# A change to a kernel

A Trainium2 kernel in raw Bass. Each change is traced through the code before it is run; then its result is given, and at the end why.

## The inputs

From the reference program:

~~~python
D_MODEL = 1024
BATCH = 1
SEQ = 512
DEPTH = 2
DEC_BATCH = 8
DEC_SEQ = 1
PAST_LEN = 4096
PAGE_SIZE = 128
GDN_HEADS = D_MODEL // 128
GDN_DK = 128
GDN_DV = 128
GDN_DIM = GDN_HEADS * GDN_DK
CONV_W = 4
GDN_CHUNK = 64
GDN_IN = 4 * GDN_DIM + 2 * GDN_HEADS
MLA_HEADS = D_MODEL // 128
Q_LORA = D_MODEL // 2
KV_LORA = D_MODEL // 4
NOPE_DIM = 128
ROPE_DIM = 64
QK_DIM = NOPE_DIM + ROPE_DIM
V_DIM = 128
MLA_IN = Q_LORA + KV_LORA + ROPE_DIM
ROPE_THETA = 10000.0
ATTN_BLOCK = 128
SOFTMAX_SCALE = QK_DIM ** -0.5
PEER_HEADS = 8
N_KEYS = 128
N_EXPERTS = N_KEYS * N_KEYS
PEER_TOPK = 16
PEER_QDIM = 256
PEER_HALF = PEER_QDIM // 2
PEER_BLOCK = 128
EPS = 1e-6
N_GDN = (DEPTH + 1) // 2
N_MLA = DEPTH // 2
kernel_name = 'hybrid_gdn_mla_peer_step'
~~~

The reference program's inputs, by name, type and shape:

~~~text
x_prompt: float32 [1, 512, 1024]
x_sample: float32 [8, 1, 1024]
cache_latent: float32 [1, 320, 128, 256]
cache_krope: float32 [1, 320, 128, 64]
cache_kscale: float32 [1, 320, 128, 8]
page_table: int32 [8, 32]
state_ssm: float32 [1, 8, 8, 128, 128]
state_conv: float32 [1, 8, 3, 3072]
norm_mix: float32 [2, 1024]
norm_ffn: float32 [2, 1024]
gdn_w_in: float32 [1, 1024, 4112]
gdn_conv_w: float32 [1, 4, 3072]
gdn_a_log: float32 [1, 8]
gdn_dt_bias: float32 [1, 8]
gdn_out_norm: float32 [1, 128]
gdn_w_out: float32 [1, 1024, 1024]
mla_w_in: float32 [1, 1024, 832]
mla_cq_norm: float32 [1, 512]
mla_ckv_norm: float32 [1, 256]
mla_w_uq: float32 [1, 512, 1536]
mla_q_norm: float32 [1, 192]
mla_k_norm: float32 [1, 192]
mla_w_uk: float32 [1, 256, 8, 128]
mla_w_uv: float32 [1, 256, 8, 128]
mla_w_out: float32 [1, 1024, 1024]
peer_w_q: float32 [2, 1024, 2048]
peer_sub_keys: float32 [2, 8, 2, 128, 128]
peer_u: float32 [2, 16384, 1024]
peer_v: float32 [2, 16384, 1024]
~~~

## The kernel

This version passes the check below. Parts that the changes do not touch are left out, as marked.

~~~python
from contextlib import ExitStack
import concourse.bass as bass
from concourse import mybir
ALU = mybir.AluOpType
ACT = mybir.ActivationFunctionType
AX = mybir.AxisListType
F32 = mybir.dt.float32
U32 = mybir.dt.uint32
ds = bass.ds
P = 128
D = 1024
KD = D // P
SEQ = 512
NT = SEQ // P
NS = 8
ROWS = SEQ + NS
H = 8
HD = 128
# ... lines 19 to 28 left out
TOPK = 16
# ... lines 30 to 33 left out
RING = 8
# ... lines 35 to 37 left out
def after(eng, *waits):
    for sem, value in waits:
        if not isinstance(value, int) or value > 0:
            eng.wait_ge(sem, value)
# ... lines 42 to 47 left out
apart = Apart()
class Core:
    def __init__(self, nc, ctx, ins, outs):
        self.nc, self.ctx, self.i, self.o = nc, ctx, ins, outs
        self.n = 0
        self.phase = 0
        apart.idle = nc.alloc_semaphore("idle")
        self.x = self.sbuf(ctx, "x", [P, NT, D])
        self.xs = self.sbuf(ctx, "xs", [NS, D])
# ... lines 57 to 60 left out
    def sbuf(self, ctx, name, shape, dtype=F32):
# ... lines 62 to 68 left out
        self.core, self.per = core, per
# ... lines 70 to 73 left out
    def at(self, name, i, k):
        return self.sems[name], i * self.per[name] + k
# ... lines 76 to 83 left out
def norm(core, gain, xn, xns, xnT):
    nc = core.nc
    T = NT + 1
    with Marks(core, "norm", gain=16, sum=T, root=T, inv=2 * T, row=T, turned=2 * T, copied=T, copied2=T) as s, ExitStack() as ctx:
        g = core.sbuf(ctx, "gain", [P, D])
        junk = core.sbuf(ctx, "junk", [P, D])
        stat = core.sbuf(ctx, "stat", [P, 3, NT + 1])
        bank = [core.psum(ctx, "turn", [P, 4, P]) for _ in range(4)]
        def normed(t):
            return xn[:, t, :] if t < NT else xns[:, :]
        with nc.Block() as block:
            @block.sync
            def _(sp):
                sp.dma_start(g[:, :], gain.to_broadcast([P, D])).then_inc(s["gain"], 16)
            @block.scalar
            def _(act):
                for t in range(NT + 3):
# ... lines 101 to 109 left out
                    if t >= 2:
                        n = rows_of(core, t - 2)[1]
                        act.wait_ge(s["turned"], 2 * (t - 2) + 1)
                        act.activation(xnT[:, 0:4, P * (t - 2):P * (t - 2) + n], bank[2 * (t % 2)][:, :, :n], ACT.Copy).then_inc(s["copied"], 1)
            @block.vector
            def _(dve):
                for t in range(NT + 2):
                    if t <= NT:
                        x, n = rows_of(core, t)
                        dve.wait_ge(s["sum"], t + 1)
                        dve.tensor_scalar(stat[:n, 1, t:t + 1], stat[:n, 0, t:t + 1], 1.0 / D, EPS, ALU.mult, ALU.add).then_inc(s["inv"], 1)
# ... lines 121 to 126 left out
                    if t:
                        n = rows_of(core, t - 1)[1]
                        dve.wait_ge(s["turned"], 2 * (t - 1) + 2)
                        dve.tensor_copy(xnT[:, 4:8, P * (t - 1):P * (t - 1) + n], bank[2 * ((t - 1) % 2) + 1][:, :, :n]).then_inc(s["copied2"], 1)
# ... lines 131 to 147 left out
def gdn_in(core, xnT, F, Fs, taps, ba):
    nc = core.nc
    W = 4
    NC, PAD = KINDS * H, CW - 1
    PART = ROWS // 2
    with Marks(core, "gdn", **{f"landed{w}": 16 for w in range(W)}, small=48, made=1, raw=1, sraw=1, kept=1, conved=1, silu=1,
               sconv=1, stored=32, bas=1, bac=2, zero=3) as s, ExitStack() as ctx:
        landed = [s[f"landed{w}"] for w in range(W)]
# ... lines 156 to 166 left out
        with nc.Block() as block:
            @block.sync
            def _(sp):
# ... lines 170 to 172 left out
                for c in range(W):
                    sp.dma_start(w[:, c, :, :], core.i["w_gdn"][c]).then_inc(landed[c], 16)
                with sp.Fori(1, NC // W) as i:
                    for c in range(W):
                        after(sp, (made, i * W + (c - W + 1)))
                        sp.dma_start(w[:, c, :, :], core.i["w_gdn"][ds(i * W + c, 1), :, :, :].rearrange("o p k n -> (o p) k n")).then_inc(landed[c], 16)
# ... lines 179 to 184 left out
            def _(pe):
                pe.wait_ge(small, 48)
                for t in range(NT + 1):
                    n = P if t < NT else NS
                    for k in range(KD):
                        last = pe.matmul(pba[:n, t, :], xnT[:, k, P * t:P * t + n], wba[:, k, :], start=k == 0, stop=k == KD - 1)
                last.then_inc(bas, 1)
                with pe.Fori(0, NC // W) as i:
                    for c in range(W):
                        after(pe, (landed[c], (i + 1) * 16), (raw, i * W + max(c - 1, 0)))
                        for k in range(KD):
                            for r in range(2):
                                last = pe.matmul(acc[c % 2][:, r, :], w[:, c, k, :], xnT[:, k, PART * r:PART * r + PART], start=k == 0, stop=k == KD - 1)
# ... lines 198 to 249 left out
def gdn_gate(core, ba, cols, srep, gout):
    nc = core.nc
    N = NT * H
    with Marks(core, "gate", inp=32, step=17, acts=6, summed=2) as s, ExitStack() as ctx:
# ... lines 254 to 325 left out
def gdn_norm(core, F, cols):
    nc = core.nc
    B = 4
    with Marks(core, "norms", square=1, summed=1, root=1, inv=2) as s, ExitStack() as ctx:
# ... lines 330 to 354 left out
def gdn_seq(core, F, cols, gout):
# ... lines 356 to 364 left out
    with Marks(core, "seq", rowed=8, staged=2, summed=2, diff=4, decay=4, masks=4, normed=6, signed=2,
# ... lines 366 to 368 left out
               gated=2) as s, ExitStack() as ctx:
# ... lines 370 to 377 left out
        S = two("S", (P, NT + 1, P))
        st = two("st", (P, 3, NT))
        pA, pB, pC, pD = ([core.psum(ctx, n, [P, NT, P]) for _ in range(2)] for n in ("pA", "pB", "pC", "pD"))
        at = s.at
        with nc.Block() as block:
# ... lines 383 to 404 left out
            def _(act):
                with act.Fori(0, H // 2) as i:
                    for a in range(2):
                        h = 2 * i + a
                        apart(act, at("turned", i, 0))
# ... lines 410 to 555 left out
def gdn_dec(core, Fs, srep, gout, os):
    nc = core.nc
    G, N = 4, H * NS
    with Marks(core, "dec", square=3, sums=2, root=2, prep=7, staged=4, landed0=16, landed1=16, u_made=2, tmp=6,
               o_made=2, o_out=2, stored=32, post=6) as s, ExitStack() as ctx:
        at = s.at
# ... lines 562 to 578 left out
        with nc.Block() as block:
            @block.sync
            def _(sp):
                def states(i, a):
                    sp.dma_start(S0[a][:, :, :], core.i["state_ssm"][ds((2 * i + a) * G, G), :, :].rearrange("j k v -> k j v")).then_inc(s[f"landed{a}"], 16)
# ... lines 584 to 596 left out
            def _(act):
# ... lines 598 to 601 left out
                with act.Fori(0, N // G // 2) as i:
                    for a in range(2):
                        apart(act, at("u_made", i, 0))
# ... lines 605 to 614 left out
            def _(pe):
# ... lines 616 to 618 left out
                with pe.Fori(0, N // G // 2) as i:
                    for a in range(2):
                        after(pe, (s[f"landed{a}"], i * 16 + 16), at("staged", i, 2 * a + 2), at("tmp", i, 0))
# ... lines 622 to 659 left out
def out_proj(core, rows, weight):
    nc = core.nc
    HALF = D // 2
    B = 4
    with Marks(core, "out", landed0=16, landed1=16, made=1, added=1) as s, ExitStack() as ctx:
        w = core.sbuf(ctx, "w", [P, KD, D])
        bank = [core.psum(ctx, "bank", [P, HALF]) for _ in range(B)]
        with nc.Block() as block:
            @block.sync
            def _(sp):
                for c in range(2):
                    sp.dma_start(w[:, :, HALF * c:HALF * c + HALF], weight.rearrange("(k p) n -> p k n", p=P)[:, :, HALF * c:HALF * c + HALF]).then_inc(s[f"landed{c}"], 16)
            @block.tensor
            def _(pe):
                for c in range(2):
                    pe.wait_ge(s[f"landed{c}"], 16)
# ... lines 676 to 692 left out
GRP_C = 4
# ... lines 694 to 712 left out
        self.pick = sb(ctx, "pick", [n, 2, TOPK])
        self.low = sb(ctx, "low", [n, 1])
        self.e = sb(ctx, "e", [n, TOPK])
        self.z = sb(ctx, "z", [n, 2])
def top_k(dve, s, name, v, k, scores, counting, index, half):
    n = k.n
    done = [TOP_HALF * half]
    def step(ins):
        ins.then_inc(s[name], 1)
        done[0] += 1
    def then(ins):
        step(ins)
        apart(dve, s.at(name, v, done[0]))
    def best(lots):
        for values, numbers, data, rest in lots:
            last = dve.max(values[:, 0:8], data)
            (then if data is lots[-1][2] else step)(last)
        for values, numbers, data, rest in lots:
            step(dve.max_index(numbers[:, 0:8], values[:, 0:8], data))
        for values, numbers, data, rest in lots:
            last = dve.match_replace(rest, values[:, 0:8], data, -3.0e38)
            (then if data is lots[-1][2] else step)(last)
        for values, numbers, data, rest in lots:
            last = dve.max(values[:, 8:16], rest)
            (then if data is lots[-1][2] else step)(last)
        for values, numbers, data, rest in lots:
            last = dve.max_index(numbers[:, 8:16], values[:, 8:16], rest)
            (then if data is lots[-1][2] else step)(last)
    def wide(col):
        return col.rearrange("p (a o) -> p a o", o=1).to_broadcast([n, TOPK, TOPK])
    if half == 0:
        best([(k.sv[:, p, :], k.si[:, p, :], scores[:n, p, :], k.rest[:, p, :]) for p in range(2)])
        assert done[0] == TOP_HALF, done[0]
        return
    step(dve.tensor_copy(k.sif[:, :, :], k.si[:, :, :]))
    then(dve.tensor_tensor(k.cand[:, :, :], wide(k.sv[:, 0, :]), k.sv[:, 1:2, :].to_broadcast([n, TOPK, TOPK]), ALU.add))
    best([(k.tv[:, :], k.ti[:, :], k.cand[:, :, :].rearrange("p a b -> p (a b)"), k.crest[:, :, :].rearrange("p a b -> p (a b)"))])
    step(dve.tensor_scalar(k.low[:, :], k.tv[:, 0:1], -1.0, None, ALU.mult))
    assert done[0] == TOP_LOW
    step(dve.tensor_scalar(k.tab[:, 0, :], k.ti[:, :], 4, None, ALU.logical_shift_right))
    then(dve.tensor_scalar(k.tab[:, 1, :], k.ti[:, :], TOPK - 1, None, ALU.bitwise_and))
    then(dve.tensor_copy(k.tabf[:, :, :], k.tab[:, :, :]))
    for p in range(2):
        last = dve.tensor_tensor(k.hit[:, p, :, :], wide(k.tabf[:, p, :]),
                                 counting[:n, :].rearrange("p (o b) -> p o b", o=1).to_broadcast([n, TOPK, TOPK]), ALU.is_equal)
        (then if p else step)(last)
    for p in range(2):
        last = dve.tensor_tensor(k.hit[:, p, :, :], k.hit[:, p, :, :], k.sif[:, p:p + 1, :].to_broadcast([n, TOPK, TOPK]), ALU.mult)
        (then if p else step)(last)
# ... lines 762 to 768 stand in the diff
    UNITS = NT * H
# ... lines 770 to 776 stand in the diff
        sk = core.sbuf(ctx, "sk", [P, 2 * H, NK])
        counting = core.sbuf(ctx, "counting", [P, TOPK])
        same = core.sbuf(ctx, "same", [P, NS, NS])
        ring = core.sbuf(ctx, "ring", [P, RING, 2 * D])
        k = TopK(core, ctx, P)
        idx = [core.sbuf(ctx, "idx", [P, TOPK], U32) for _ in range(2)]
        gate = core.sbuf(ctx, "gate", [P, TOPK])
        gated = [core.sbuf(ctx, "gated", [P, TOPK, P]) for _ in range(2)]
        hs = [core.sbuf(ctx, "hs", [P, TOPK]) for _ in range(2)]
        hg = [core.sbuf(ctx, "hg", [P, TOPK]) for _ in range(2)]
        diag = core.sbuf(ctx, "diag", [P, RING, P])
        ks = TopK(core, ctx, NS)
        sidx = core.sbuf(ctx, "sidx", [NS, H * TOPK])
        sgate = core.sbuf(ctx, "sgate", [NS, H * TOPK])
        sidxT = core.sbuf(ctx, "sidxT", [P, NS], U32)
        sgateT = core.sbuf(ctx, "sgateT", [P, NS])
        shs = core.sbuf(ctx, "shs", [P, 3, NS])
        sac = core.sbuf(ctx, "sac", [P, NS, NS])
        pS = core.psum(ctx, "pS", [P, 2, NK])
        pT = core.psum(ctx, "pT", [P, 2, NK])
        pq = core.psum(ctx, "pq", [P, SEQ])
        pqs = core.psum(ctx, "pqs", [P, NS])
        po = [core.psum(ctx, "po", [P, D]) for _ in range(2)]
        def turns(eng, head):
            head(0, True, False)
            with eng.Fori(1, H - 1) as h:
                head(h, False, False)
            head(H - 1, False, True)
        with nc.Block() as block:
            @block.sync
            def _(sp):
                for p in range(2):
                    sp.dma_start(w[:, p, :, :], weight[p]).then_inc(s[f"w{p}"], 16)
                sp.dma_start(sk[:, :, :], keys).then_inc(s["inp"], 16)
                sp.dma_start(counting[:, :], core.i["counting"]).then_inc(s["inp"], 16)
                sp.dma_start(same[:, :, :], core.i["same"]).then_inc(s["inp"], 16)
                with sp.Fori(1, H) as h:
                    for p in range(2):
                        after(sp, at("q_made", h - 1, p + 1))
# ... lines 816 to 836 stand in the diff
                    after(act, at("q_made", h, p + 1))
                    if not isinstance(h, int) or h:
                        after(act, at("scored", NT * h - 1, 1), at("sscored", h, 0))
                    act.activation(q[:, p, start:SEQ], pq[:, start:], ACT.Copy).then_inc(s["q_out"], 1)
                    act.activation(q[:, p, SEQ:], pqs[:, :], ACT.Copy).then_inc(s["q_out"], 1)
                def weigh(v):
                    after(act, at("top", v, TOP_LOW), at("gate", v, 0))
                    act.activation(k.e[:, :], k.tv[:, :], ACT.Exp, bias=k.low[:, 0:1], accum_out=k.z[:, 0:1]).then_inc(s["exped"], 1)
                for p in range(2):
                    after(act, (s["q_first"], p + 1))
                    act.activation(q[:, p, 0:P], po[p][:, 0:P], ACT.Copy).then_inc(s["first_out"], 1)
                for p in range(2):
                    queries(0, p, P)
                weigh(0)
                def head(h, first, last):
                    for t in range(NT):
                        u, a = NT * h + t, t % 2
                        if t == 2 and not last:
                            queries(h + 1, 0)
                        for g in range(GRPS):
                            after(act, at("dot", u, GRP_C * (g + 1)))
                            act.activation(hg[a][:, GRP_C * g:GRP_C * g + GRP_C], hs[a][:, GRP_C * g:GRP_C * g + GRP_C], ACT.Gelu).then_inc(s["gelu"], 1)
                            after(act, at("gelu", u, g + 1), at("spread", u, 1))
                            for c in range(GRP_C * g, GRP_C * g + GRP_C):
                                if c == RING or c == 0:
                                    after(act, at("pv", u, c - RING + GRP_C) if c or t or not first else (s["pv"], 0))
                                act.activation(diag[:, c % RING, :], gated[a][:, c, :], ACT.Copy, scale=hg[a][:, c:c + 1]).then_inc(s["diag"], 1)
                            if g == WEIGH_G and not (last and t == NT - 1):
                                weigh(u + 1)
                            if g == WEIGH_G and t == 2:
                                after(act, at("stop", h, TOP_LOW), at("sgate", h, 0))
                                act.activation(ks.e[:, :], ks.tv[:, :], ACT.Exp, bias=ks.low[:, 0:1], accum_out=ks.z[:, 0:1]).then_inc(s["sexped"], 1)
                        if t == 2 and not last:
                            queries(h + 1, 1)
                turns(act, head)
                act.wait_ge(s["sdot"], NS)
                act.activation(shs[:, 1, :], shs[:, 0, :], ACT.Gelu).then_inc(s["sgelu"], 1)
            @block.vector
            def _(dve):
                def weighed(v, b):
                    after(dve, at("exped", v, 1))
                    dve.reciprocal(k.z[:, 1:2], k.z[:, 0:1]).then_inc(s["gate"], 1)
                    after(dve, at("gate", v, 1))
                    dve.tensor_scalar(gate[:, :], k.e[:, :], k.z[:, 1:2], None, ALU.mult).then_inc(s["gate"], 1)
                    after(dve, at("gate", v, 2))
                    dve.tensor_tensor(gated[b][:, :, :], core.const[:, C_ID:C_ID + 1, :].to_broadcast([P, TOPK, P]),
                                      gate[:, :].rearrange("p (c o) -> p c o", o=1).to_broadcast([P, TOPK, P]), ALU.mult).then_inc(s["spread"], 1)
                def retrieve(v, b, half):
                    if half == 0:
                        apart(dve, at("scored", v, 1), at("exped", v, 0))
                    top_k(dve, s, "top", v, k, pS, counting, idx[b][:, :], half)
                dve.wait_ge(s["inp"], 48)
                retrieve(0, 0, 0)
                retrieve(0, 0, 1)
                weighed(0, 0)
                def add(u, t):
                    after(dve, at("pv", u, TOPK))
                    dve.tensor_tensor(core.x[:, t, :], po[t % 2][:, :], core.x[:, t, :], ALU.add).then_inc(s["added"], 1)
                def head(h, first, last):
                    for t in range(NT):
                        u, a = NT * h + t, t % 2
                        more = not (last and t == NT - 1)
                        for c in range(TOPK):
                            after(dve, at(f"landed{c % RING}", u, 16 * (c // RING + 1)))
                            dve.scalar_tensor_tensor(ring[:, c % RING, 0:D], ring[:, c % RING, 0:D], 1.0, xn[:, t, :],
                                                     ALU.mult, ALU.mult, accum_out=hs[a][:, c:c + 1]).then_inc(s["dot"], 1)
                            if c == 3 and not more:
                                dve.wait_ge(s["flip"], 1)
                                dve.tensor_copy(sidxT[:, :], pT[:, 0, 0:NS]).then_inc(s["flipped"], 1)
                                dve.tensor_copy(sgateT[:, :], pT[:, 1, 0:NS]).then_inc(s["flipped"], 1)
                            if c == 3 and more:
                                retrieve(u + 1, 1 - a, 0)
                            if c == 7 and more:
                                retrieve(u + 1, 1 - a, 1)
                            if c == 11:
                                if t or not first:
                                    add(u - 1, (t - 1) % NT)
                                if more:
                                    weighed(u + 1, 1 - a)
                            if c == 13 and t == 0:
                                apart(dve, at("sscored", h, 1), at("sexped", h, 0))
# ... lines 918 to 924 left out
                                dve.tensor_scalar(part(sgate, h, TOPK), ks.e[:, :], ks.z[:, 1:2], None, ALU.mult).then_inc(s["sgate"], 1)
                turns(dve, head)
                add(UNITS - 1, NT - 1)
                for b in range(NS):
                    dve.wait_ge(s["rowed"], b + 1)
                    dve.wait_ge(s[f"landed{b}"], 32 * UNITS + 16)
                    dve.scalar_tensor_tensor(ring[:, b, 0:D], ring[:, b, 0:D], 1.0, po[b % 2][:, :], ALU.mult, ALU.mult,
                                             accum_out=shs[:, 0, b:b + 1]).then_inc(s["sdot"], 1)
                dve.wait_ge(s["sgelu"], 1)
                dve.wait_ge(s["flipped"], 2)
                dve.tensor_tensor(shs[:, 2, :], shs[:, 1, :], sgateT[:, :], ALU.mult).then_inc(s["sact"], 1)
                dve.wait_ge(s["sact"], 1)
                dve.tensor_tensor(sac[:, :, :], same[:, :, :], shs[:, 2, :].rearrange("p (b o) -> p b o", o=1).to_broadcast([P, NS, NS]), ALU.mult).then_inc(s["sact"], 1)
                dve.wait_ge(s["spv"], 1)
                dve.tensor_tensor(core.xs[:, :], po[0][:NS, :], core.xs[:, :], ALU.add).then_inc(s["sadded"], 1)
            @block.tensor
            def _(pe):
                def queries(h, p, k0, k1, start=0):
                    if k0 == 0:
                        after(pe, at(f"w{p}", h, 16), at("q_out", h, 2 * p))
                    for j in range(k0, k1):
                        pe.matmul(pq[:, start:], w[:, p, j, :], xnT[:, j, start:SEQ], start=j == 0, stop=j == KD - 1)
                        last = pe.matmul(pqs[:, :], w[:, p, j, :], xnT[:, j, SEQ:ROWS], start=j == 0, stop=j == KD - 1)
                    if k1 == KD:
                        last.then_inc(s["q_made"], 1)
                def score(v, h, t):
                    after(pe, at("q_out", h, 4) if not isinstance(v, int) or v else (s["first_out"], 2), at("top", v, 0))
                    for p in range(2):
                        last = pe.matmul(pS[:, p, :], q[:, p, P * t:P * t + P], sk[:, :, :].rearrange("p s n -> p (s n)")[:, ds(h * (2 * NK) + p * NK, NK)], start=True, stop=True)
                    last.then_inc(s["scored"], 1)
                for p in range(2):
                    pe.wait_ge(s[f"w{p}"], 16)
                    for j in range(KD):
                        last = pe.matmul(po[p][:, 0:P], w[:, p, j, :], xnT[:, j, 0:P], start=j == 0, stop=j == KD - 1)
                    last.then_inc(s["q_first"], 1)
                pe.wait_ge(s["inp"], 48)
                score(0, 0, 0)
                for p in range(2):
                    queries(0, p, 0, KD, P)
                def head(h, first, last_head):
                    for t in range(NT):
                        u, a = NT * h + t, t % 2
                        if t < NT - 1:
                            score(u + 1, h, t + 1)
                        elif not last_head:
                            score(u + 1, h + 1, 0)
                        if t >= 2 or not first:
                            after(pe, at("added", u - 1, 0))
                        if last_head and t == NT - 1:
                            pe.wait_ge(s["sgate"], 2 * H)
# ... lines 975 to 981 stand in the diff
                            last.then_inc(s["pv"], 1)
                            if c == 1 and t == 0:
                                apart(pe, at("stop", h, 0))
                                for p in range(2):
                                    last = pe.matmul(pT[:NS, p, :], q[:, p, SEQ:], sk[:, :, :].rearrange("p s n -> p (s n)")[:, ds(h * (2 * NK) + p * NK, NK)], start=True, stop=True)
                                last.then_inc(s["sscored"], 1)
                            if t == 1 and c % 4 == 3 and not last_head:
                                queries(h + 1, 0, c // 2 - 1, c // 2 + 1)
                            if t == 2 and 3 <= c < 11 and not last_head:
                                queries(h + 1, 1, c - 3, c - 2)
                turns(pe, head)
                pe.wait_ge(s["added"], UNITS)
                for b in range(NS):
                    if b >= 2:
                        pe.wait_ge(s["sdot"], b - 1)
                    for e in range(2):
                        last = pe.matmul(po[b % 2][:, HALF * e:HALF * e + HALF], core.const[:NS, C_ID, b:b + 1].to_broadcast([NS, P]),
# ... lines 999 to 1004 stand in the diff
                last.then_inc(s["spv"], 1)
SCALE = QK ** -0.5
def turned_by(x, cos, sin, t1, t2, rope):
    def half(a, j):
        return a[:, :, j:j + 1, :]
    return [lambda dve: dve.tensor_tensor(t1, x, cos, ALU.mult),
            lambda dve: dve.tensor_tensor(half(t2, 0), half(x, 1), half(sin, 0), ALU.mult),
            lambda dve: dve.tensor_tensor(half(t2, 1), half(x, 0), half(sin, 1), ALU.mult),
            lambda dve: dve.tensor_tensor(rope, t1, t2, ALU.add)]
def mla_in(core, xnT, lat, kr, cqT, ckvT, krTs, cos, sin):
    nc = core.nc
    T = NT + 1
    HR = RD // 2
    with Marks(core, "min", w_q=16, w_k=16, gain=64, proj=1, square=2, mean=1, root=1, inv=1, normed=2, rope=4, turned=1, copied=3,
               stored=32) as s, ExitStack() as ctx:
        at = s.at
        w = core.sbuf(ctx, "w", [P, KD, MIN])
        gq = core.sbuf(ctx, "gq", [P, QL])
        gk = core.sbuf(ctx, "gk", [P, KL])
        junk = core.sbuf(ctx, "junk", [P, QL + KL])
        st = core.sbuf(ctx, "st", [P, T, 3, 2])
        cq = core.sbuf(ctx, "cq", [P, T, QL])
        t1 = core.sbuf(ctx, "t1", [P, T, RD])
        t2 = core.sbuf(ctx, "t2", [P, T, RD])
        pq = [core.psum(ctx, "pq", [P, QL]) for _ in range(2)]
        pk = [core.psum(ctx, "pk", [P, KL + RD]) for _ in range(2)]
        pt = core.psum(ctx, "pt", [P, 4, P])
        pu = core.psum(ctx, "pu", [P, 3, P])
        with nc.Block() as block:
            @block.sync
            def _(sp):
                wd = core.i["w_mla_in"].rearrange("(k p) n -> p k n", p=P)
                sp.dma_start(w[:, :, 0:QL], wd[:, :, 0:QL]).then_inc(s["w_q"], 16)
                sp.dma_start(w[:, :, QL:], wd[:, :, QL:]).then_inc(s["w_k"], 16)
                sp.dma_start(gq[:, :], core.i["g_cq"].to_broadcast([P, QL])).then_inc(s["gain"], 16)
                sp.dma_start(gk[:, :], core.i["g_ckv"].to_broadcast([P, KL])).then_inc(s["gain"], 16)
                sp.dma_start(cos[:, :, :], core.i["cos"]).then_inc(s["gain"], 16)
                sp.dma_start(sin[:, :, :], core.i["sin"]).then_inc(s["gain"], 16)
                sp.wait_ge(s["normed"], 2 * T)
                sp.wait_ge(s["rope"], 4 * T)
                for name, tile in (("lat", lat), ("kr", kr)):
                    sp.dma_start(core.o[name + "_p"].rearrange("(t p) r -> p t r", p=P), tile[:, 0:NT, :]).then_inc(s["stored"], 16)
                    sp.dma_start(core.o[name + "_s"], tile[:NS, NT, :]).then_inc(s["stored"], 16)
                sp.wait_ge(s["stored"], 64)
            @block.tensor
            def _(pe):
                pe.wait_ge(s["w_q"], 16)
                for t in range(T + 1):
                    if t < T:
# ... lines 1054 to 1056 left out
                        for k in range(KD):
                            pe.matmul(pq[t % 2][:n, :], xnT[:, k, P * t:P * t + n], w[:, k, 0:QL], start=k == 0, stop=k == KD - 1)
                        after(pe, (s["w_k"], 16))
                        for k in range(KD):
                            last = pe.matmul(pk[t % 2][:n, :], xnT[:, k, P * t:P * t + n], w[:, k, QL:], start=k == 0, stop=k == KD - 1)
# ... lines 1062 to 1115 left out
def mla_qkv(core, lat, kr, cqT, ckvT, cos, sin, q, kn, kr8, v, ksc, wuv):
# ... lines 1117 to 1119 left out
    with Marks(core, "qkv", w_k=16, w_v=16, w_q=16, gain=32, gains=1, q_made=1, q_out=1, k_made=1, v_made=1, v_out=1, k_square=2, q_square=1, rope=4, stat=11,
               root=2, k_out=3, q_done=2, stored=32) as s, ExitStack() as ctx:
        at = s.at
# ... lines 1123 to 1134 left out
        pv = core.psum(ctx, "pv", [P, H, HD])
        with nc.Block() as block:
# ... lines 1137 to 1148 left out
            def _(pe):
                for t in range(T):
# ... lines 1151 to 1156 left out
                    if t < NT:
                        after(pe, at("v_out", t, 0), (s["w_v"], 16))
                        project(pv[:, :, :].rearrange("p h d -> p (h d)"), 2, ckvT, wuv, H * HD).then_inc(s["v_made"], 1)
# ... lines 1160 to 1164 left out
            def _(act):
                for t in range(T):
                    n = P if t < NT else NS
                    if t < NT:
                        after(act, at("v_made", t, 1))
                        act.activation(v[:n, t, :, :], pv[:n, :, :], ACT.Copy).then_inc(s["v_out"], 1)
# ... lines 1171 to 1230 left out
def mla_seq(core, q, kn, kr8, v, oT):
    nc = core.nc
    with Marks(core, "att", q_staged=4, k_staged=6, q_turned=2, k_turned=2, q_copied=4, k_copied=4, scored=2 * NT, low=2 * NT, exped=2 * NT,
               inv=2 * NT, p_done=2 * NT, p_turned=2 * NT, p_even=NT, p_odd=NT, summed=2, out=2) as s, ExitStack() as ctx:
        at = s.at
# ... lines 1236 to 1246 left out
        with nc.Block() as block:
# ... lines 1248 to 1255 left out
            def _(act):
                with act.Fori(0, H // 2) as i:
                    for a in range(2):
                        apart(act, at("q_turned", i, 0))
# ... lines 1260 to 1275 left out
                    for a in range(2):
                        apart(act, at("summed", i, a + 1))
# ... lines 1278 to 1336 left out
def mla_dec(core, q, ckvT, krTs, ksc, wuv, os):
# ... lines 1338 to 1344 left out
    with Marks(core, "pag", inp=96, step=17, turned=1, lat_made=1, self_made=1,
               idx=2, lc0=16, lc1=16, lr0=16, lr1=16, lk0=16, lk1=16,
               flip=2 * NG, half0=2 * NG, half1=2 * NG, keyr=2 * NG, dotted=2 * NG, lined=2 * NG, staged=4, scored=2, soft0=10, soft1=10, maxed=2, spread=2, exped=4,
               pv=2, v_out=2, v_turned=2, o=6, final=1) as s, ExitStack() as ctx:
        at = s.at
# ... lines 1350 to 1353 left out
        idx = [core.sbuf(ctx, "idx", [P, 1], U32) for _ in range(2)]
# ... lines 1355 to 1370 left out
        S = [core.sbuf(ctx, "S", [P, PER, H]) for _ in range(2)]
# ... lines 1372 to 1391 left out
        with nc.Block() as block:
# ... lines 1393 to 1400 left out
            def _(pool):
                def gather(a, *lots):
                    for dst, src, name in lots:
                        pool.indirect_dma_start(out=flat(dst[a]), out_offset=None, in_=core.i[src],
                                                in_offset=bass.IndirectOffsetOnAxis(ap=idx[a][:, 0:1], axis=0)).then_inc(s[f"{name}{a}"], 16)
                latents, keys, factors = (c, "cache_latent", "lc"), (kr, "cache_krope", "lr"), (ks, "cache_kscale", "lk")
                for a in range(2):
                    pool.wait_ge(s["idx"], a + 1)
                    gather(a, latents, keys, factors)
                with pool.Fori(1, TURNS) as i:
                    for a in range(2):
                        apart(pool, at("idx", i, a + 1), at("flip", i - 1, NG * (a + 1)))
                        gather(a, keys)
                        apart(pool, at(f"soft{a}", i - 1, 1))
                        gather(a, factors)
                        apart(pool, at("pv", i - 1, a + 1))
                        gather(a, latents)
            @block.scalar
            def _(act):
# ... lines 1420 to 1423 left out
                def value_out(i, a):
                    after(act, at("pv", i, a + 1), at("v_turned", i, a))
                    act.activation(vs[:, :], pO[:, :], ACT.Copy).then_inc(s["v_out"], 1)
                def turn(i, first):
                    for a in range(2):
                        for g in range(NG):
# ... lines 1430 to 1432 left out
                            if a or not first:
# ... lines 1434 to 1441 left out
            def _(pe):
# ... lines 1443 to 1482 left out
                def step(i, a, g, first):
# ... lines 1484 to 1486 left out
                    if n or not first:
                        after(pe, at("half0", i, n - 1), at("half1", i, n - 1))
                    flips(i, a, g)
                    if n or not first:
# ... lines 1491 to 1494 left out
                    if n >= 2 or not first:
                        if g == 2 and (a or not first):
                            b = before(i, a)
                            apart(pe, at(f"soft{b[1]}", b[0], 1))
# ... lines 1499 to 1507 left out
                def values(i, a):
# ... lines 1509 to 1512 left out
                    last.then_inc(s["pv"], 1)
# ... lines 1514 to 1519 left out
                def turn(i, first):
                    for a in range(2):
                        for g in range(NG):
                            step(i, a, g, first)
                            if a or not first:
# ... lines 1525 to 1539 left out
            def _(dve):
# ... lines 1541 to 1545 left out
                def number(v, a):
                    dve.tensor_copy(idx[a][:, :], part(ptf, v, 1)).then_inc(s["idx"], 1)
# ... lines 1548 to 1584 left out
                def largest(i, a):
                    after(dve, at("scored", i, a + 1), (s[f"lk{a}"], i * 16 + 16), at("pv", i, 0))
# ... lines 1587 to 1614 left out
                def turn(i, first):
                    for a in range(2):
                        for g in range(NG):
                            after(dve, at("flip", i, NG * a + g + 1))
                            dve.tensor_copy(cT[g % 2][:, 1, :, :], b1[g % 2][:, :, :]).then_inc(s["half1"], 1)
                            if g or a or not first:
                                line(i, NG * a + g)
                            if a or not first:
                                {1: largest, 2: over_all, 3: lowered, 6: summed, 7: divided}.get(g, lambda i, a: None)(*before(i, a))
                            if g == 4:
                                apart(dve, at("dotted", i, NG * a + 1))
                                stage(2 * i + a + 1, 1 - a)
                                apart(dve, at(f"lc{a}", i, 16), at(f"lr{a}", i, 16), at(f"lk{a}", i, 16))
# ... lines 1628 to 1655 left out
def gdn_layer(core):
    with ExitStack() as ctx:
# ... lines 1658 to 1660 left out
        gout = core.sbuf(ctx, "gout", [P, 1])
        cols = core.sbuf(ctx, "cols", [P, 8, NT * H])
        srep = core.sbuf(ctx, "srep", [P, 3, H * NS])
        with ExitStack() as early:
            ba = core.sbuf(early, "ba", [P, NT + 1, 2 * H])
            taps = core.sbuf(early, "taps", [P, QKV, CW, NS])
            xnT = core.sbuf(early, "xnT", [P, KD, ROWS])
            with ExitStack() as rows:
                xn = core.sbuf(rows, "xn", [P, NT, D])
                xns = core.sbuf(rows, "xns", [NS, D])
                norm(core, core.i["norm_mix"][0:1, :], xn, xns, xnT)
            gdn_in(core, xnT, F, Fs, taps, ba)
            gdn_gate(core, ba, cols, srep, gout)
        gdn_dec(core, Fs, srep, gout, os)
        gdn_norm(core, F, cols)
        gdn_seq(core, F, cols, gout)
        out_proj(core, lambda k, t: F[:, k, P * t:P * t + P] if t < NT else os[:, k * NS:k * NS + NS], core.i["w_gdn_out"])
def mla_layer(core):
    with ExitStack() as ctx:
        oT = core.sbuf(ctx, "oT", [P, H, SEQ])
        os = core.sbuf(ctx, "os", [P, H * NS])
        ckvT = core.sbuf(ctx, "ckvT", [P, 2, ROWS])
        krTs = core.sbuf(ctx, "krTs", [RD, NS])
        ksc = core.sbuf(ctx, "ksc", [P, NT + 1, H])
        wuv = core.sbuf(ctx, "wuv", [P, 2, H * HD])
        q = core.sbuf(ctx, "q", [P, NT + 1, H, QK])
        with ExitStack() as keys:
            kn = core.sbuf(keys, "kn", [P, NT, H, HD])
            kr8 = core.sbuf(keys, "kr8", [P, NT, H, RD])
            v = core.sbuf(keys, "v", [P, NT, H, HD])
            with ExitStack() as early:
                lat = core.sbuf(early, "lat", [P, NT + 1, KL])
                kr = core.sbuf(early, "kr", [P, NT + 1, RD])
                cqT = core.sbuf(early, "cqT", [P, QL // P, ROWS])
                cos = core.sbuf(early, "cos", [P, NT + 1, RD])
                sin = core.sbuf(early, "sin", [P, NT + 1, RD])
                with ExitStack() as normed:
                    xnT = core.sbuf(normed, "xnT", [P, KD, ROWS])
                    with ExitStack() as rows:
                        xn = core.sbuf(rows, "xn", [P, NT, D])
                        xns = core.sbuf(rows, "xns", [NS, D])
                        norm(core, core.i["norm_mix"][1:2, :], xn, xns, xnT)
                    mla_in(core, xnT, lat, kr, cqT, ckvT, krTs, cos, sin)
                mla_qkv(core, lat, kr, cqT, ckvT, cos, sin, q, kn, kr8, v, ksc, wuv)
            mla_seq(core, q, kn, kr8, v, oT)
        mla_dec(core, q, ckvT, krTs, ksc, wuv, os)
        out_proj(core, lambda k, t: oT[:, k, P * t:P * t + P] if t < NT else os[:, k * NS:k * NS + NS], core.i["w_mla_out"])
def peer_layer(core, layer):
    with ExitStack() as ctx:
        xn = core.sbuf(ctx, "xn", [P, NT, D])
# ... lines 1711 to 1717 stand in the diff
        load(core)
        gdn_layer(core)
        peer_layer(core, 0)
        mla_layer(core)
        peer_layer(core, 1)
        store(core)
def host(x):
    import numpy as np
    def c(a):
        return np.ascontiguousarray(a)
    def slices(w):
        k, n = w.shape
        return c(w.reshape(k // P, P, n // P, P).transpose(2, 1, 0, 3))
    j, i = np.arange(P)[:, None], np.arange(P)[None, :]
    tiles = [i == j, j >= 0, i >= j, i > j, np.where(i <= j, 0.0, NEG)]
    tiles += [(i // (2 << l) == j // (2 << l)) & ((i >> l) % 2 == 1) & ((j >> l) % 2 == 0) for l in range(LEVELS)]
    w = np.asarray(x["gdn_w_in"])[0]
    where = np.concatenate([np.arange(SEQ).reshape(NT, P), np.full((1, P), PAST)]).T.astype(np.float32)
    freq = np.float32(ROPE_THETA) ** (-np.arange(RD // 2, dtype=np.float32) / np.float32(RD // 2))
    angle = where[:, :, None] * freq
    cos, sin = np.cos(angle), np.sin(angle)
    return {
        "const": c(np.stack([np.broadcast_to(t, (P, P)).astype(np.float32) for t in tiles], 1)),
        "x_prompt": c(x["x_prompt"][0]), "x_sample": c(x["x_sample"][:, 0]),
        "norm_mix": c(x["norm_mix"]), "norm_ffn": c(x["norm_ffn"]),
        "w_gdn": slices(w[:, :KINDS * H * P]), "w_ba": c(w[:, KINDS * H * P:].reshape(KD, P, 2 * H).transpose(1, 0, 2)),
        "conv_w": c(x["gdn_conv_w"][0].reshape(CW, QKV, P).transpose(2, 1, 0).reshape(P, QKV * CW)),
        "state_conv": c(x["state_conv"][0].reshape(NS, CW - 1, QKV, P).transpose(3, 2, 1, 0)),
        "dt_bias": c(x["gdn_dt_bias"]), "a_log": c(x["gdn_a_log"]), "g_out": c(x["gdn_out_norm"][0].reshape(P, 1)),
        "state_ssm": c(x["state_ssm"][0].transpose(1, 0, 2, 3).reshape(H * NS, P, P)),
        "w_gdn_out": c(x["gdn_w_out"][0]),
        "counting": c(np.broadcast_to(np.arange(TOPK, dtype=np.float32), (P, TOPK))),
        "same": c(np.broadcast_to(np.eye(NS, dtype=np.float32), (P, NS, NS))),
        "w_mla_in": c(x["mla_w_in"][0]), "g_cq": c(x["mla_cq_norm"]), "g_ckv": c(x["mla_ckv_norm"]),
        "cos": c(np.concatenate([cos, cos], 2)), "sin": c(np.concatenate([-sin, sin], 2)),
        "w_uk": c(x["mla_w_uk"][0].reshape(KL, H * HD)), "w_ukT": c(x["mla_w_uk"][0].transpose(2, 1, 0)),
        "w_uv": c(x["mla_w_uv"][0].reshape(KL, H * HD)), "w_uq": c(x["mla_w_uq"][0]),
        "g_q": c(x["mla_q_norm"]), "g_k": c(x["mla_k_norm"]), "w_mla_out": c(x["mla_w_out"][0]),
        "page_table": c(x["page_table"]), "rest": (np.arange(P) % GRP).astype(np.float32).reshape(P, 1),
        "cache_latent": c(x["cache_latent"][0].reshape(-1, PER * KL)), "cache_krope": c(x["cache_krope"][0].reshape(-1, PER * RD)),
# ... lines 1758 to 1764 stand in the diff
    "lat_p": (SEQ, KL), "kr_p": (SEQ, RD), "ksc_p": (SEQ, H), "lat_s": (NS, KL), "kr_s": (NS, RD), "ksc_s": (NS, H),
    "ssm_p": (H, P, P), "conv_p": (P, QKV, CW - 1), "ssm_s": (H * NS, P, P), "conv_s": (P, QKV, CW - 1, NS),
}
def kernel(**inputs):
    import numpy as np
    import concourse.bacc as bacc
    from concourse.bass_utils import run_bass_kernel_spmd
    nc = bacc.Bacc("TRN2", target_bir_lowering=False, num_devices=1)
    arrays = {f"in_{n}": a for n, a in host({n: np.asarray(a) for n, a in inputs.items()}).items()}
    ins = {n[3:]: nc.dram_tensor(n, a.shape, mybir.dt.from_np(a.dtype), kind="ExternalInput").ap() for n, a in arrays.items()}
    outs = {n: nc.dram_tensor(f"out_{n}", shape, F32, kind="ExternalOutput").ap() for n, shape in OUTS.items()}
    program(nc, ins, outs)
    result = run_bass_kernel_spmd(nc, [arrays], core_ids=[0]).results[0]
    o = {n: np.asarray(result[f"out_{n}"]) for n in OUTS}
    return (o["y_prompt"][None], o["y_sample"][:, None],
            o["lat_p"][None, None], o["kr_p"][None, None], o["ksc_p"][None, None],
            o["ssm_p"][None, None], o["conv_p"].transpose(2, 1, 0).reshape(1, 1, CW - 1, QKV * P),
            o["lat_s"][None, :, None], o["kr_s"][None, :, None], o["ksc_s"][None, :, None],
            o["ssm_s"].reshape(H, NS, P, P).transpose(1, 0, 2, 3)[None],
            o["conv_s"].transpose(3, 2, 1, 0).reshape(1, NS, CW - 1, QKV * P))
~~~

## The check

Each version is built for the chip and then run in the instruction-level simulator with its race detector on. The run must end, and the outputs must be finite and agree with the reference within bounds. A version can fail by a data race, a semaphore race, a deadlock, NaN or inf, wrong values, a read of memory that it has not written, or a refusal by the build. The simulator fills memory that was never written with NaN and refuses most reads of bytes that still belong to an earlier tile. The race detector takes semaphore waits and drains, with what follows from them, as order. Queue order serves between TensorE's matmuls and transposes, except in the row-tile case below; on another engine it does not order a compute instruction's write after an earlier compute instruction's read, whatever the distance. It also counts as data races, when nothing orders them, two engines on one PSUM bank and 32-partition quadrant, reads included; two matmuls from different row tiles of one tiling mode into one bank and quadrant; and two Pool instructions in which different Q7 cores both read or both write the same 16 partitions, the cores being counted from each operand's start partition. A wait on an engine's compute instruction covers its earlier compute instructions. Most reads of SBUF or PSUM bytes last written under another tensor's name are refused, padding included.

## Change 1, to the kernel above

~~~diff
--- before.py
+++ after.py
@@ -762,7 +762,7 @@
     then(dve.tensor_reduce(k.pick[:, :, :], k.hit[:, :, :, :], AX.X, ALU.add))
     step(dve.scalar_tensor_tensor(index, k.pick[:, 0, :], float(NK), k.pick[:, 1, :], ALU.mult, ALU.add))
     assert done[0] == TOP_STEPS, done[0]
-def peer(core, xn, xns, xnT, weight, keys, uv):
+def peer(core, xn, xns, xnT, weight, keys, tables):
     nc = core.nc
     HALF = D // 2
     GRPS = TOPK // GRP_C
@@ -770,7 +770,7 @@
     with Marks(core, "peer", inp=48, w0=16, w1=16, q_first=2, first_out=2, q_made=2, q_out=4, scored=1, top=TOP_STEPS, exped=1, gate=2, spread=1,
                dot=TOPK, gelu=GRPS, diag=TOPK, pv=TOPK, added=1, sscored=1, stop=TOP_STEPS, sexped=1, sgate=2, flip=1,
                flipped=2, rowed=1, sdot=1, sgelu=1, sact=2, spv=1, sadded=1,
-               **{f"landed{r}": 32 for r in range(RING)}) as s, ExitStack() as ctx:
+               **{f"{n}{r}": 32 for r in range(RING) for n in ("landed", "valued")}) as s, ExitStack() as ctx:
         at = s.at
         w = core.sbuf(ctx, "w", [P, 2, KD, P])
         q = core.sbuf(ctx, "q", [P, 2, ROWS])
@@ -816,21 +816,26 @@
                         sp.dma_start(w[:, p, :, :], weight[ds(2 * h + p, 1), :, :, :].rearrange("o p k n -> (o p) k n")).then_inc(s[f"w{p}"], 16)
             @block.gpsimd
             def _(pool):
+                def fetch(r, e, numbers):
+                    pool.indirect_dma_start(out=ring[:, r, D * e:D * e + D], out_offset=None, in_=tables[e],
+                                            in_offset=bass.IndirectOffsetOnAxis(ap=numbers, axis=0)).then_inc(s[f"{('landed', 'valued')[e]}{r}"], 16)
                 def head(h, first, last):
                     for t in range(NT):
                         u = NT * h + t
                         apart(pool, at("top", u, TOP_STEPS))
                         for c in range(TOPK):
                             if c >= RING or t or not first:
+                                apart(pool, at("dot", u, c - RING + 1))
+                            fetch(c % RING, 0, idx[t % 2][:, c:c + 1])
+                            if c >= RING or t or not first:
                                 apart(pool, at("pv", u, c - RING + 1))
-                            pool.indirect_dma_start(out=ring[:, c % RING, :], out_offset=None, in_=uv,
-                                                    in_offset=bass.IndirectOffsetOnAxis(ap=idx[t % 2][:, c:c + 1], axis=0)).then_inc(s[f"landed{c % RING}"], 16)
+                            fetch(c % RING, 1, idx[t % 2][:, c:c + 1])
                 turns(pool, head)
                 pool.wait_ge(s["flipped"], 2)
                 for j in range(NS):
                     pool.wait_ge(s["pv"], UNITS * TOPK - RING + j + 1)
-                    pool.indirect_dma_start(out=ring[:, j, :], out_offset=None, in_=uv,
-                                            in_offset=bass.IndirectOffsetOnAxis(ap=sidxT[:, j:j + 1], axis=0)).then_inc(s[f"landed{j}"], 16)
+                    for e in range(2):
+                        fetch(j, e, sidxT[:, j:j + 1])
             @block.scalar
             def _(act):
                 def queries(h, p, start=0):
@@ -975,7 +980,7 @@
                             pe.transpose(pT[:, 0, 0:NS], sidx[:, :], core.const[:NS, C_ID, 0:NS])
                             pe.transpose(pT[:, 1, 0:NS], sgate[:, :], core.const[:NS, C_ID, 0:NS]).then_inc(s["flip"], 1)
                         for c in range(TOPK):
-                            after(pe, at("diag", u, c + 1))
+                            after(pe, at("diag", u, c + 1), at(f"valued{c % RING}", u, 16 * (c // RING + 1)))
                             for e in range(2):
                                 last = pe.matmul(po[a][:, HALF * e:HALF * e + HALF], diag[:, c % RING, :], ring[:, c % RING, D + HALF * e:D + HALF * e + HALF],
                                                  start=c == 0, stop=c == TOPK - 1)
@@ -999,6 +1004,8 @@
                                          xns[:, HALF * e:HALF * e + HALF], start=True, stop=True)
                     last.then_inc(s["rowed"], 1)
                 pe.wait_ge(s["sact"], 2)
+                for b in range(NS):
+                    pe.wait_ge(s[f"valued{b}"], 32 * UNITS + 16)
                 for e in range(2):
                     for b in range(NS):
                         last = pe.matmul(po[0][:NS, HALF * e:HALF * e + HALF], sac[:, b, :], ring[:, b, D + HALF * e:D + HALF * e + HALF], start=b == 0, stop=b == NS - 1)
@@ -1711,7 +1718,7 @@
         xns = core.sbuf(ctx, "xns", [NS, D])
         xnT = core.sbuf(ctx, "xnT", [P, KD, ROWS])
         norm(core, core.i["norm_ffn"][layer:layer + 1, :], xn, xns, xnT)
-        peer(core, xn, xns, xnT, core.i[f"w_peer{layer}"], core.i[f"keys{layer}"], core.i[f"uv{layer}"])
+        peer(core, xn, xns, xnT, core.i[f"w_peer{layer}"], core.i[f"keys{layer}"], (core.i[f"u{layer}"], core.i[f"v{layer}"]))
 def program(nc, ins, outs):
     with ExitStack() as ctx:
         core = Core(nc, ctx, ins, outs)
@@ -1758,7 +1765,7 @@
         "cache_kscale": c(x["cache_kscale"][0].reshape(-1, PER * H)),
         **{f"w_peer{l}": slices(x["peer_w_q"][l]) for l in range(2)},
         **{f"keys{l}": c(x["peer_sub_keys"][l].reshape(2 * H, NK, P).transpose(2, 0, 1)) for l in range(2)},
-        **{f"uv{l}": np.concatenate([x["peer_u"][l], x["peer_v"][l]], 1) for l in range(2)},
+        **{f"{n}{l}": c(x[f"peer_{n}"][l]) for n in "uv" for l in range(2)},
     }
 OUTS = {
     "y_prompt": (SEQ, D), "y_sample": (NS, D),
~~~

### Trace

1. The diff by hunks.
 - The signature of `peer` takes `tables` in place of `uv`.
 - Marks: 8 new semaphores, `valued0..7`, each 32 per unit like `landed0..7`.
 - Pool: each 2D-wide gather becomes two D-wide gathers into `ring[:, r, 0:D]` (waits on `dot`, raises `landed`) and `ring[:, r, D:2D]` (waits on `pv`, raises `valued`). The sample tail issues both halves after one `pv` wait.
 - PE: each pv matmul pair also waits on `valued`, and so does the final sample product.
 - Host and caller: `u{l}` and `v{l}` arrays replace `uv{l}`.

2. Shapes and names. The old host joined u and v along axis 1 to fill a row of 2*D = 2048, so each table has D = 1024 columns. `ring[:, r, D * e:D * e + D]` is [128, 1024], one row per index. The inputs dict is keyed by host names, so `core.i["u0"]` and `core.i["v0"]` exist. The f-string for the semaphore yields `landed{r}` for e=0 and `valued{r}` for e=1, and both are in Marks. SBUF and PSUM sizes do not change. Indirect DMA from the Pool queue is what the Trainium skill's DMA page assigns to GPSIMD.

3. Do the u half's writes follow the readers of the same bytes? The only user of columns 0:D in the loop is the in-place `scalar_tensor_tensor`, which raises `dot`.
 - Unit 0, c=0..7: no earlier user, no wait.
 - Unit 0, c=8: waits `dot` >= 1, which is the end of the use of slot 0 by c=0.
 - Unit 5, c=0: waits 80-7 = 73 = 64+9, the dot c=8 of unit 4 in slot 0.
 - Unit 31, c=15: waits 496+8 = 504, the dot c=7 of that unit, slot 7.
 Each is the exact previous user of the slot. The v gather and the dot touch disjoint columns, so their overlap in time is harmless.

4. Do the v half's writes follow PE's reads? The wait `at("pv", u, c - RING + 1)` stands directly before `fetch(c % RING, 1, ...)`. `pv` is raised by the e=1 matmul, the later of the two that read D:2D. For unit 0, c=8 it is 1; for unit 5, c=0 it is 73. PE matmuls complete in program order, so this covers both.

5. Does PE read v rows only after they land? Slot c%8 waits `u*32 + 16*(c//8+1)`. Unit 0: c=0 waits valued0 >= 16, c=8 waits >= 32. Unit 5: c=7 waits valued7 >= 176, c=15 waits >= 192. The gathers into one slot per unit are two, giving 32. Can two gathers in flight on one semaphore mix their increments, as the DMA page warns? The next gather for slot r is issued after the `pv` of the previous one, and PE waited for that one's full count first. For `landed` the same follows from `dot`: DVE passed the full count before the dot. So each semaphore has one gather in flight.

6. The index buffer has a new late reader. DVE overwrites `idx[1 - a]` in `retrieve(u + 1, 1 - a, 1)` after c=7 of unit u, while unit u-1's v gathers read that buffer. Earlier, DVE's own `landed` waits in unit u-1 covered every gather; now they count only the u gathers. Is c=15's v gather of unit u-1 ordered before the overwrite? `add(u - 1, ...)` waits on `pv` only at c=11, too late. But `retrieve(u + 1, 1 - a, 0)` at c=3 waits `at("scored", v, 1)` with v = u+1. PE issues `score(u + 1, ...)` at the top of unit u, after unit u-1's whole c loop, in which it waited `valued0..7` up to (u-1)*32+32. For u=1: valued7 >= 32 is passed before score(2), and DVE needs `scored` >= 3 before it writes idx[0]. The chain gather completion, `valued`, PE, `scored`, DVE is unbroken. Closed for the first, middle and last pairs of units.

7. Other buffers that leaned on the old coupling of `landed` to `pv`.
 - `hs[a]` is written by dots of unit u and was read in unit u-2 by gelu and, through `hg`, by diag. The first u gather of unit u is issued on the in-order Pool queue after the v gather c=15 of unit u-1, which waited `pv` >= 16(u-1)+8. That implies all of unit u-2's pv, hence its gelu.
 - `gated[1 - a]` is rewritten after `add(u - 1)`, which waits for all 16 pv of u-1.
 - `diag` slots keep their own `pv` wait on ACT.
 All still hold.

8. Can the waits form a cycle? Pool at unit 0, c=8: u waits dot 1, v waits pv 1; the next u gather stands behind that. pv 1 needs diag 1, gelu group 0, dots 0..3, `landed0..3`, all among the first eight free gathers, plus valued0. For c=11, the group that needs dots 8..11 requires the v gather of c=10 to have passed pv 3, and group 0 supplies pv 1..4. For c=15: the preceding v gather c=14 needs pv 7, from group 1. At a unit start, u of c=0 waits dot 9 of the previous unit, which needs only a u gather already issued there. PE's `valued` for c needs only pv of c-8. The `added` and `scored` lines are untouched. No cycle appears.

9. Sample tail. `fetch(j, 0)` follows `pv` >= 512-8+j+1 = 505+j; pv of c=8+j implies its dot through diag and gelu, so both halves of slot j are free. `sidxT` is guarded by `flipped` >= 2. DVE waits `landed{b}` >= 1040, and PE waits `valued{b}` >= 1040 before reading `ring[:, b, D...]`: 32*32+16 = 1040, and the 32 units supply 1024. The v gathers depend on nothing PE does after that wait. Every gather is waited on before the block ends, so none outlives it.

10. Remaining points. The two gathers read the same index column from partition 0, so the Q7 core mapping agrees. Ring bytes of both halves are written under `ring` before any read. Up to 16 gathers are outstanding at the start instead of 8, of half the length; the Trainium skill gives no figure for the ring's capacity in these terms, but 16 x 128 row moves spread over 16 engines is 128 each. Marks' allocation of semaphores is left out; 37 names become 45 against 256 per core.

11. Weighing. The riskiest new access is the v gather's read of `idx` against DVE's rewrite one unit later; it is closed by `apart(dve, at("scored", v, 1), ...)` with PE's new `valued` wait ahead of `score`. No fault was found in the printed lines. The forecast is that the version passes, with a small doubt over unseen allocation and register details.

Verdict before the run: it passes the check (chance of passing: 87 in 100).

### Result

The version failed with a data race.

~~~text
RaceCondition: Single-core race (core 0)
WRITE(diag_160) without proper synchronization with prior op READ(diag_160) which is PE instruction #1987, but this WRITE is only synchronized with PE instructions through #1985.
Prior Instruction I-6984 :  PE Matmult out=[dt.float32@po_186_set+512:[[1024, 128], [1, 512]]] in=[dt.float32@ring_135_set+15872:[[16384, 128], [1, 512]], dt.float32@diag_160_set+896:[[1024, 128], [1, 128]]] start_tensor_calc=False stop_tensor_calc=False tile_size=(128, 128) tile_position=(0, 0)  update:S[peer_pv_9]++1
Current Instruction I-4812 : ACT Activation out=[dt.float32@diag_160_set+896:[[1024, 128], [1, 128]]] in=[dt.float32@gated_154_set+1920:[[2048, 128], [1, 128]], 0, dt.float32@hg_158_set+15:[[16, 128], [1, 1]], 0] func=ActivationFunctionType.Copy  update:S[peer_diag_9]++1
~~~

## Trying a fix

The message sets ACT's write of `diag` slot 7 (+896), from `gated` and `hg` column 15 (c=15), against PE #1987: the e=1 matmul of c=7 (`ring` +15872, slot 7), raising `pv` 8. The write is ordered only through #1985, the e=1 matmul of c=6, `pv` 7. ACT's own waits stand at c=0 and c=8; the latter covers `pv` 4. Slots of c=12..15 leaned on `dot` 16, whose gather waited `pv` 8. The changed u gather of c=15 waits only `dot`; Pool order lends it `pv` 7 from c=14's v gather. Step 7 missed this. Likewise c=7 lacks `pv` 16 of the previous unit. ACT must wait itself before each group of four; delaying u gathers for `pv` would undo the change.

~~~diff
--- before.py
+++ after.py
@@ -864,5 +864,5 @@
                             after(act, at("gelu", u, g + 1), at("spread", u, 1))
                             for c in range(GRP_C * g, GRP_C * g + GRP_C):
-                                if c == RING or c == 0:
+                                if c % GRP_C == 0:
                                     after(act, at("pv", u, c - RING + GRP_C) if c or t or not first else (s["pv"], 0))
                                 act.activation(diag[:, c % RING, :], gated[a][:, c, :], ACT.Copy, scale=hg[a][:, c:c + 1]).then_inc(s["diag"], 1)
~~~

The waits become the previous unit's `pv` 12 and 16, then this unit's `pv` 4 and 8, exactly the last readers of each four slots; in the first unit c=4 asks for 0 and is skipped. The original kernel already forced 16 and 8 through `landed` and `dot`, so no new cycle is expected. Buffers and semaphores stay the same. The remaining risk is another dependence on the old gather order, perhaps in unprinted lines. Chance of passing: 88 in 100.

The patched version passed the check.

The pass confirms that the race is gone; the patched version was not run on a chip. The patch cures it, and no part of the change is given up. The wait at c=12 supplies the missing order. "Likewise c=7 lacks `pv` 16" is false: the dots of c=4..7 follow DVE's wait at c=3, for `scored` or `flip`, raised after that `pv`. The c=4 wait only repeats this, and "before each group of four" asks too much.

## Why change 1 failed

A slot may be rewritten only after its last reader has finished, and ACT can learn that from its own wait or from a chain that reaches that reader. Before the change, the joint gather's `at("pv", u, c - RING + 1)` reached ACT through `landed`, `dot` and gelu. A chip is exposed too: the Trainium skill's architecture overview calls unsynchronised concurrent access a real hazard, and nothing that ACT has waited for says that PE has finished its matmuls of c=7.

The trace in hindsight. Step 7 went wrong: "`diag` slots keep their own `pv` wait on ACT." That assumed a wait for every slot, while the printed condition `c == RING or c == 0` gives only pv 16u-4 and 16u+4, so slots 4..7 have no direct wait.

Step 7 listed the buffers that leaned on the old coupling of `landed` to `pv`, yet did no count for `diag`. Running c=15 would have shown pv 16u+8 needed and 16u+7 implied. Step 3 had shown that the new u gather waits for the `dot` of the slot's previous use, which does not imply the `pv` of that use.

The `idx` chain in step 6 and the `landed` and `valued` counts in steps 5 and 9 hold up. No run showed a second fault.

To carry over. When one DMA is split and one half takes a weaker wait, list every buffer whose reuse was ordered through the old DMA's completion, and compute for each slot the last reader's count against the count still implied, including the last slot of each group.
